# A change to a kernel

A Trainium2 kernel in raw Bass. Each change is traced through the code before it is run; then its result is given, and at the end why.

## The inputs

From the reference program:

~~~python
D_MODEL = 1024
BATCH = 1
SEQ = 512
DEPTH = 2
HEAD_DIM = 64
GROUP_HEADS = 4
GROUP_WIDTH = GROUP_HEADS * HEAD_DIM
N_MIXERS = 4
MIX_WIDTH = N_MIXERS * GROUP_WIDTH
DIFF_HALF = HEAD_DIM // 2
MLSTM_CHUNK = 64
MLSTM_CONV = 4
HGRN_KEY = 64
HGRN_CHUNK = 16
NSA_KV_DIM = HEAD_DIM
CMP_LEN = 32
CMP_STRIDE = 16
SEL_BLOCK = 64
SEL_TOPK = 16
WINDOW = 512
Q_BLOCK = 128
N_GROUPS = 4
EXPERTS_PER_GROUP = 8
TOPK_IN_GROUP = 2
D_EXPERT = 256
EPS = 1e-6
NEG_INF = -1e30
LB_FLOOR = 1e-30
F32 = jnp.float32
IN_WIDTHS = (
    GROUP_WIDTH, GROUP_WIDTH, GROUP_WIDTH,
    GROUP_WIDTH, GROUP_WIDTH, GROUP_WIDTH, GROUP_HEADS, GROUP_HEADS, GROUP_WIDTH,
    GROUP_HEADS * HGRN_KEY, GROUP_HEADS * HGRN_KEY, GROUP_WIDTH, GROUP_WIDTH,
    GROUP_WIDTH, 6 * NSA_KV_DIM, 3 * GROUP_HEADS,
)
IN_COLS = sum(IN_WIDTHS)
kernel_name = "hymba_style_diffattn_mlstm_hgrn2_nsa_hmoe"
~~~

The reference program's inputs, by name, type and shape:

~~~text
x: float32 [1, 512, 1024]
norm_mix: float32 [2, 1024]
norm_ffn: float32 [2, 1024]
w_in: float32 [2, 1024, 3476]
w_out: float32 [2, 1024, 1024]
diff_q_gain: float32 [2, 32]
diff_k_gain: float32 [2, 32]
diff_lambda: float32 [2, 4, 32]
diff_sub_gain: float32 [2, 4, 64]
mlstm_conv: float32 [2, 4, 512]
mlstm_gate_bias: float32 [2, 2, 4]
mlstm_out_gain: float32 [2, 4, 64]
hgrn_lower_bounds: float32 [2, 256]
hgrn_out_gain: float32 [2, 4, 64]
nsa_cmp_pos: float32 [2, 2, 32, 64]
nsa_cmp_w1: float32 [2, 2, 2048, 64]
nsa_cmp_w2: float32 [2, 2, 64, 64]
nsa_q_gain: float32 [2, 64]
nsa_k_gain: float32 [2, 3, 64]
nsa_out_gain: float32 [2, 4, 64]
moe_w_group: float32 [2, 1024, 4]
moe_b_group: float32 [2, 4]
moe_w_expert: float32 [2, 1024, 32]
moe_b_expert: float32 [2, 32]
moe_w_gate: float32 [2, 4, 8, 1024, 256]
moe_w_up: float32 [2, 4, 8, 1024, 256]
moe_w_down: float32 [2, 4, 8, 256, 1024]
~~~

## The kernel

This version passes the check below. Parts that the changes do not touch are left out, as marked.

~~~python
import math
from contextlib import ExitStack
import numpy as np
import concourse.bass as bass
from concourse import mybir
F32 = mybir.dt.float32
I32 = mybir.dt.int32
ALU = mybir.AluOpType
ACT = mybir.ActivationFunctionType
AX = mybir.AxisListType
LAYERS, SEQ, DIM = 2, 512, 1024
P = 128
NC = SEQ // P
KD = DIM // P
# ... lines 15 to 18 left out
EPS = 1e-6
# ... lines 20 to 22 left out
EXPERTS, GROUPS, PER_GROUP, FF = 32, 4, 8, 256
# ... lines 24 to 46 left out
R_NK, R_BG, R_BE, R_LAM, RW = 0, 192, 196, 228, 356
C_NM, C_NF, C_CONV, C_POS, C_LB, C_GB, C_QK, C_OG, CW = 0, 8, 16, 32, 64, 68, 70, 75, 83
K_ID, K_LVL, K_CAUS, K_CMPB, K_CMPV, K_SEG, K_IOTA = (
    0, 128, 896, 1024, 1520, 1644, 2156)
K_SLOT, K_BLK, K_THR, K_UP, K_FOLD, K_T2, K_T4, K_HALF, K_OOB, K_MASK, K_WAIT, KW_ALL = (
# ... lines 52 to 70 left out
SLOTS = 64
BLOCKS = 48
TABW = BLOCKS + 4
OUTSIDE = 8192
# ... lines 75 to 81 stand in the diff
        if k + 1 < PAIRED // 2:
            out += [("S", i) for i in UNITS[k + 1]]
        elif k + 1 < len(UNITS) and (k + 1 - PAIRED // 2) % 2 == 0:
            out += [("S", UNITS[k + 1][0]), ("S", UNITS[k + 2][0])]
# ... lines 86 to 92 left out
def psum_plan():
    at, used, turn = {}, [0] * 8, {}
    rings = {"tiles": (0, 1, 2), "side": (3, 4, 5, 6, 7), "all": tuple(range(8))}
    def add(ring, key):
        banks = rings[ring]
        b = banks[turn.get(ring, 0) % len(banks)]
        turn[ring] = turn.get(ring, 0) + 1
        at[key] = (b, used[b])
        used[b] += 1
    ends = []
    for l in range(LAYERS):
# ... lines 104 to 131 left out
        for h in range(HEADS):
            add("side", (l, "mb", h))
            for s in range(NC):
                add("side", (l, "ms", h, s))
            add("side", (l, "mo", h))
        for k in range(KD):
            add("all", (l, "qk", k))
        for o in range(2):
            add("all", (l, "cs", o))
        for kind, i in attention_order():
            add("all", (l, kind, i))
        for k in YT_ORDER:
            add("all", (l, "yt", k))
# ... lines 145 to 153 stand in the diff
    return at, ends
class Steps:
    def __init__(self, eng, own):
        self.eng, self.own, self.n = eng, own, {}
    def count(self, ins, sem):
        ins.then_inc(sem, 1)
        self.n[id(sem)] = self.n.get(id(sem), 0) + 1
        return self.n[id(sem)]
    def then(self, ins, sem=None):
        sem = self.own if sem is None else sem
        self.eng.wait_ge(sem, self.count(ins, sem))
def build(nc, d, out):
    ctx = ExitStack()
    with ctx:
        def sb(name, shape, dt=F32):
            return ctx.enter_context(nc.sbuf_tensor(name, shape, dt))
        def sem(name):
            return ctx.enter_context(nc.semaphore(name))
        X = sb("X", [P, NC, DIM])
        K = sb("K", [P, KW_ALL])
        R = sb("R", [P, RW])
        C = sb("C", [P, CW])
        M = sb("area", [P, 43104])
        st = sb("stats", [P, ST])
        def area(a, shape):
            n = int(np.prod(shape))
            v = M[:, a:a + n]
            if len(shape) == 2:
                v = v.rearrange("p (a b) -> p a b", a=shape[0])
            if len(shape) == 3:
                v = v.rearrange("p (a b c) -> p a b c", a=shape[0], b=shape[1])
            return v
        tok = area(0, [NC, DIM])
        hT = area(39008, [KD, SEQ])
# ... lines 188 to 202 left out
        gA, gM, gMt = (area(a, [SEQ])[0:HEADS, :] for a in (37968, 38480, 34896))
        Vm = area(21584, [NC, HEADS, HD + 1])
        WT = area(22624, [2, 1280])
        D = area(33872, [2, SEQ])
        E = area(34896, [2, SEQ])
        b = area(25680, [2, SEQ])
        kk = area(26704, [2, SEQ])
        Xe = area(27728, [2, SEQ])
        qt = area(28752, [2, SEQ])
        kt = area(29776, [2, SEQ])
        kn = area(30800, [2, NC, P])
        A = area(31824, [HEADS, SEQ])
        St = M[:, 0:2048].rearrange("p (a v i) -> p a v i", a=2, v=HD)
        U = M[:, 2048:4096].rearrange("p (a v i) -> p a v i", a=2, v=HD)
        decay = M[:, 25680:27728].rearrange("p (a v i) -> p a v i", a=2, v=HD)
        ysq = area(0, [NC, GW])
        msq = area(25184, [NC, HD])
# ... lines 220 to 227 stand in the diff
        actT = area(12700, [2, P])
        rt = area(12956, [NC, 36])
        wr = area(13100, [KD, 36])
        rtmp = area(37968, [16 * EXPERTS])
        hots = area(38480, [NC, 2 * EXPERTS])
        hots8 = area(38480, [2 * NC, EXPERTS])
        rk = area(38736, [NC + 1, EXPERTS])
        nblk = area(38896, [EXPERTS])
        bend = area(38928, [EXPERTS])
        bst = area(38960, [EXPERTS])
        hg = area(21584, [2, 512])
# ... lines 239 to 244 left out
        selsum = area(24880, [NC, EXPERTS])
        tab = area(25008, [3, TABW])
        yc = area(25680, [NC, 2 * DIM])
        ident = K[:, K_ID:K_ID + P]
        caus = K[:, K_CAUS:K_CAUS + P]
        index = sb("index", [P, 2, 2], I32)
        psum = [ctx.enter_context(nc.psum_tensor(f"bank{i}", [P, 512], F32)) for i in range(8)]
        at, ends = psum_plan()
# ... lines 253 to 264 left out
        ms, rs = small(152), small(152)
# ... lines 266 to 277 left out
        group_logits = small(NC, GROUPS, PER_GROUP)
        rank, blk, quot = (small(2 * NC) for _ in range(3))
        ebf = small(TABW)
        which = small(2 * NC)
# ... lines 282 to 288 stand in the diff
        s = {n: sem(n) for n in names}
        full = [sem(f"bank_full{i}") for i in range(8)]
        free = [sem(f"bank_free{i}") for i in range(8)]
        x_in = [sem(f"x_in{c}") for c in range(NC)]
# ... lines 293 to 298 left out
        h_rows = nc.dram_tensor("h_rows", (2 * SEQ, 512), F32, kind="Internal").ap()
        y_rows = nc.dram_tensor("y_rows", (4 * SEQ, 512), F32, kind="Internal").ap()
        def take(eng, key):
            b, n = at[key]
            if n:
                eng.wait_ge(free[b], n)
            return psum[b]
        def filled(ins, key):
            ins.then_inc(full[at[key][0]], 1)
        def ready(eng, key):
            b, n = at[key]
            eng.wait_ge(full[b], n + 1)
            return psum[b]
        def release(ins, key):
            ins.then_inc(free[at[key][0]], 1)
        def copied(eng, key):
            b, n = at[key]
            eng.wait_ge(free[b], n + 1)
        def x_ready(eng, l, c=NC - 1):
            if l:
                eng.wait_ge(s["x_new"], NC * (l - 1) + c + 1)
            else:
                eng.wait_ge(x_in[c], 16)
        def pairs(eng, l):
            eng.wait_ge(s["route_ready"], l + 1)
# ... lines 324 to 355 left out
        def _(sp):
            for c in range(NC):
                sp.dma_start(X[:, c, :], d["x"][P * c:P * (c + 1), :]).then_inc(x_in[c], 16)
            sp.dma_start(K[:, :], d["constants"]).then_inc(s["const_in"], 16)
            def load_in(l, n):
# ... lines 361 to 372 left out
                sp.dma_start(wring[:, j % 2, :, 0:w], src).then_inc(w_in_sem[j % 2], 16)
            def gate_up(l, e, u, x, emptied):
                m = moe[l]
                if emptied is not None:
                    sp.wait_ge(m["gu_full"], emptied)
                i = slot(e, u)
                for j, name in enumerate(("moe_w_gate", "moe_w_up")):
                    sp.dma_start(wgu[i][:, j],
                                 d[name][l, x].rearrange("e (p k) f -> p (e k) f", p=P)).then_inc(m[f"gu_in{i}"], 16)
            def down(l, e, u, x, emptied):
                m = moe[l]
                if emptied is not None:
                    sp.wait_ge(m["y_full"], emptied)
                i = slot(e, u)
                sp.dma_start(wdn[i][:, :, :], d["moe_w_down"][l, x].rearrange("e (p k) f -> p (e k) f", p=P)) \
                    .then_inc(m[f"dn_in{i}"], 16)
# ... lines 389 to 404 stand in the diff
                    gate_up(l, e, e % 2, fixed(e), e - RING + 1)
                    if e > RING:
                        down(l, e - 1, (e - 1) % 2, fixed(e - 1), e - RING)
                down(l, PEEL - 1, 1, fixed(PEEL - 1), PEEL - RING)
                more = pairs(sp, l)
                with sp.Fori(0, more) as turn:
                    for u in range(2):
                        e = turn * 2 + (PEEL + u)
                        x = bass.ds(sp.value_load(ebt[0:1, bass.ds(e, 1)], min_val=0, max_val=EXPERTS - 1), 1)
                        emptied = sp.value_load(wait[0:1, bass.ds(e, 1)], min_val=PEEL - RING + 1, max_val=BLOCKS)
                        gate_up(l, e, u, x, emptied)
                        down(l, e, u, x, emptied)
                sp.wait_ge(m["y_full"], PEEL - 2)
# ... lines 418 to 420 left out
                for u in range(2):
                    sp.wait_ge(m[f"scatter{u}"], more * 16 + 8 * PEEL)
# ... lines 423 to 425 left out
            for l in range(LAYERS):
                if l:
                    x_ready(sp, l)
                sp.dma_start(R[:, :], d["rows"][l:l + 1, :].to_broadcast([P, RW])).then_inc(s["par_in"], 16)
                sp.dma_start(C[:, :], d["columns"][l]).then_inc(s["par_in"], 16)
                for n in range(LOADS):
                    if l == 0 or n >= 2:
                        load_in(l, n)
                    if n == 1:
                        for i in range(2):
                            sp.dma_start(w1[:, i], d["nsa_cmp_w1"][l, i].rearrange("(j p) m -> p j m", p=P)) \
                                .then_inc(s["w1_in"], 16)
                        sp.dma_start(w2[0:HD, :, :], d["nsa_cmp_w2"][l].rearrange("j k m -> k j m")) \
                            .then_inc(s["w1_in"], 16)
                    if n == 6:
                        ready(sp, (l, "ho", NC - 1, 1))
                        sp.dma_start(bias[:, :, :], d["alibi"].rearrange("p (n m) -> p n m", n=8)) \
                            .then_inc(s["bias_in"], 16)
                for k in range(KD):
                    ready(sp, (l, "yt", k))
                sp.dma_start(wr[:, :, 0:GROUPS], d["moe_w_group"][l].rearrange("(p k) n -> p k n", p=P)) \
                    .then_inc(s["wr_in"], 16)
                sp.dma_start(wr[:, :, GROUPS:], d["moe_w_expert"][l].rearrange("(p k) n -> p k n", p=P)) \
                    .then_inc(s["wr_in"], 16)
                load_first(l)
                sp.wait_ge(s["h2_ready"], l + 1)
# ... lines 452 to 457 stand in the diff
                sp.dma_start(out[P * c:P * (c + 1), :], X[:, c, :]).then_inc(s["out_done"], 16)
            sp.wait_ge(s["out_done"], 16 * NC)
        @block.tensor
        def _(pe):
            def to_channels(l, name, src):
                for k in range(KD):
                    turned(l, name, k, src[:, :, k * P:(k + 1) * P])
            def turned(l, name, k, src):
                t = take(pe, (l, name, k))
                for c in range(NC):
                    last = pe.transpose(t[:, c * P:(c + 1) * P], src[:, c, :], ident)
                filled(last, (l, name, k))
            def loaded(j):
                pe.wait_ge(w_in_sem[j % 2], 16 * (j // 2 + 1))
            def project(l, g, first, end):
# ... lines 473 to 487 left out
            def compress_hidden(l):
                pe.wait_ge(s["w1_in"], 48 * (l + 1))
# ... lines 490 to 607 left out
            def hgrn_updates(l):
                for hp in range(2):
                    copied(pe, (l, "hn", hp))
                for j in range(P // HB):
# ... lines 612 to 621 left out
                    filled(last, (l, "hu", j))
            def hgrn_out(l):
                pe.wait_ge(s["hq_in"], l + 1)
                pe.wait_ge(s["hst"], l + 1)
                for c in range(NC):
                    for o in range(2):
                        t = take(pe, (l, "ho", c, o))
                        for hp in range(2):
# ... lines 630 to 632 left out
                            for j in range(P // HB):
                                i = c * (P // HB) + j
                                last = pe.matmul(t[j * HB:(j + 1) * HB, hp * HD:(hp + 1) * HD],
                                                 qt[64 * o:64 * o + HD, hp, i * HB:(i + 1) * HB],
# ... lines 637 to 654 stand in the diff
                for i in range(2 * NC):
                    last = pe.matmul(t[:, 0:3 * TABW], oslot[:, i, :],
                                     oblk[:, i, :, :].rearrange("p a b -> p (a b)"),
                                     start=(i == 0), stop=(i == 2 * NC - 1))
                filled(last, (l, "rb"))
            def experts(l):
# ... lines 661 to 664 left out
                def turn_tokens(e, u):
# ... lines 666 to 668 left out
                    for k in range(4):
                        last = pe.transpose(psum[u][:, k * P:(k + 1) * P], hg[:, u, k * P:(k + 1) * P], ident)
                    last.then_inc(m["tr_full"], 1)
                def down(e, u, n):
                    static = isinstance(e, int)
                    pe.wait_ge(m["actT_ready"], e + 1)
                    i = slot(e, u)
                    pe.wait_ge(m[f"dn_in{i}"], n * 16)
                    if not static or e >= 2:
                        pe.wait_ge(m["y_copied"], e - 1)
                    for k in range(2):
                        for j in range(2):
                            last = pe.matmul(psum[6 + u][SLOTS * j:SLOTS * (j + 1), :],
                                             actT[:, u, SLOTS * k:SLOTS * (k + 1)],
                                             wdn[i][:, k, 512 * j:512 * (j + 1)], start=(k == 0), stop=(k == 1),
                                             tile_position=(0, SLOTS * j))
                    last.then_inc(m["y_full"], 1)
                def step(e, u, n):
# ... lines 687 to 704 left out
                    pe.wait_ge(s["const_in"], 16)
# ... lines 706 to 717 left out
            pe.wait_ge(s["const_in"], 16)
            for l in range(LAYERS):
                pe.wait_ge(s["h_ready"], l + 1)
# ... lines 721 to 773 left out
                copied(pe, (l, "cc", 1))
# ... lines 775 to 778 left out
                for k in range(KD):
                    copied(pe, (l, "yt", k))
                for j in range(2):
                    loaded(l * LOADS + len(W_IN) + j)
                for c in range(NC):
                    for j in range(2):
                        w = wring[:, (l * LOADS + len(W_IN) + j) % 2]
                        t = take(pe, (l, "wo", c, j))
                        for k in range(KD):
# ... lines 788 to 804 stand in the diff
        def _(pool):
# ... lines 806 to 811 stand in the diff
                    pool.tensor_copy(index[:, i, u:u + 1], table[:, bass.ds(e, 1)]).then_inc(m[sig], 1)
                    done = pool.to_reg(n)
                    pool.wait_ge(s["route_ready"], l + 1)
                    pool.wait_ge(m[sig], done)
                    return index[:, i, u:u + 1]
                def gather(e, u):
                    static = isinstance(e, int)
                    pool.wait_ge(s["route_ready"], l + 1)
# ... lines 820 to 822 left out
                    pool.indirect_dma_start(
                        out=hg[:, u, :], out_offset=None, in_=h_rows,
                        in_offset=bass.IndirectOffsetOnAxis(ap=at_row, axis=0),
                        bounds_check=last_h_row, oob_is_err=False).then_inc(m[f"gather{u}"], 16)
                def scatter(e, u):
                    static = isinstance(e, int)
                    pool.wait_ge(s["route_ready"], l + 1)
# ... lines 830 to 840 left out
                    gather(e, e)
                blocks(pool, more, step)
                for u in range(2):
                    scatter(more * 2 + (PEEL - 2 + u), u)
# ... lines 845 to 859 stand in the diff
            def evens(l, name, col):
                for k in range(0, KD, 2):
                    t = ready(act, (l, name, k))
                    release(act.activation(hT[:, k, :], t[:, :], ACT.Copy, scale=C[:, col + k:col + k + 1]),
                            (l, name, k))
            def qk_tiles(l, k):
                t = ready(act, (l, "qk", k))
                for where, gain in QK_COPIES[k]:
                    ins = act.activation(qk_tile(where), t[:, :], ACT.Copy, scale=gain_column(gain))
                release(ins, (l, "qk", k))
            def copies(l, g, first, end):
                for kind, a, n, what, c in TILES[g][first:end]:
                    key = ptile(l, g, kind, what, c)
                    t = ready(act, key)
                    if kind == "n":
                        ins = act.activation(Pn[:, c, what:what + n], t[:, 0:n], ACT.Copy)
                    elif what[0] == "m":
                        ins = act.activation(mraw[:, int(what[1]), 3:], t[:, :], ACT.Copy)
                    else:
                        ins = act.activation(hqf[:, int(what[1]), :], t[:, :], ACT.Copy)
# ... lines 880 to 882 left out
            def experts(l):
                m = moe[l]
                more = pairs(act, l)
                def outputs(e, u):
# ... lines 887 to 889 left out
                    act.activation(ysb[:, u, :], psum[6 + u][:, :], ACT.Copy).then_inc(m["y_copied"], 1)
                def step(e, u, _):
# ... lines 892 to 895 left out
                    act.activation(sil[:, u, :], psum[2 + u][0:SLOTS, 0:FF], ACT.Silu).then_inc(m["silu_done"], 1)
                    if e >= 1 if static else u:
                        outputs(e - 1, 1 - u)
                    if e == PEEL - 1 if static else u:
                        outputs(e, u)
# ... lines 901 to 907 stand in the diff
                copies(l, G_DQ, 0, 4)
                act.wait_ge(s["lam_d"], l + 1)
                act.activation(lam4, lam4, ACT.Exp).then_inc(s["lam_e"], 1)
# ... lines 911 to 913 left out
                for i in (2, 3):
                    copied(act, (l, "pt", f"g{i}"))
                act.activation(Xe[:, :, :], hqf[:, 2:4, :], ACT.Sigmoid).then_inc(s["hsig"], 1)
                act.activation(kk[:, :, :], hqf[:, 2:4, :], ACT.Sigmoid, scale=-1.0).then_inc(s["hsig"], 1)
                for j in range(2):
                    t = ready(act, (l, "ch", j))
                    sc.then(act.activation(posb[0:HD, j:j + 1], t[0:HD, NCMP:NCMP + 1], ACT.Copy))
                    release(act.activation(Hd[0:HD, j, :], t[0:HD, 0:NCMP], ACT.Gelu_apprx_tanh,
# ... lines 922 to 955 left out
                for j in range(P // HB):
                    t = ready(act, (l, "hu", j))[:, :].rearrange("p (a c v) -> p a v c", a=2, c=NC)
                    if j < P // HB - 1:
                        ins = act.activation(U[:, :, :, j + 1::4], t, ACT.Copy)
                    else:
                        ins = act.activation(U[:, :, :, 4::4], t[:, :, :, 0:NC - 1], ACT.Copy)
# ... lines 962 to 981 left out
                act.activation(gcol[:, 1], gcol[:, 1], ACT.Exp, scale=-1.0).then_inc(s["en_d"], 1)
                def head(h):
                    for c in range(NC):
# ... lines 985 to 992 left out
                        act.activation(E[:, c % 2, 0:n], D[:, c % 2, 0:n], ACT.Exp, scale=-1.0).then_inc(s["me"], 1)
# ... lines 994 to 1010 left out
                for k in range(len(UNITS) + 1):
                    for i in UNITS[k] if k < len(UNITS) else ():
                        n = (ITERS[i][1] + 1) * P
                        copied(act, (l, "S", i))
                        if i >= 4:
                            ready(act, (l, "T", UNIT_OF[i - 4]))
                        act.activation(prob[:, i % 4, 0:n], negS[:, i % 4, 0:n], ACT.Exp, scale=-1.0,
                                       bias=nmax[:, i:i + 1], accum_out=psumcol[:, i:i + 1]).then_inc(s["exp_done"], 1)
                    if k:
                        n = (ITERS[UNITS[k - 1][0]][1] + 1) * P
                        t = ready(act, (l, "T", k - 1))
                        if k >= 3:
                            ready(act, (l, "O", k - 3))
                        release(act.activation(probT[:, (k - 1) % 2, 0:n], t[:, 0:n], ACT.Copy), (l, "T", k - 1))
# ... lines 1025 to 1033 stand in the diff
                    act.activation(a, a, ACT.Exp).then_inc(s["rt_e"], 1)
                experts(l)
        @block.vector
        def _(dve):
            sv = Steps(dve, s["dve_own"])
            then = sv.then
# ... lines 1040 to 1056 stand in the diff
                    release(dve.tensor_scalar(hT[:, k, :], t[:, :], C[:, col + k:col + k + 1], None, ALU.mult),
                            (l, name, k))
            def qk_tiles(l, k):
                t = ready(dve, (l, "qk", k))
                for where, gain in QK_COPIES[k]:
                    ins = dve.tensor_scalar(qk_tile(where), t[:, :], gain_column(gain), None, ALU.mult)
                release(ins, (l, "qk", k))
            def masked_gains(l):
                dve.tensor_scalar(mgain[:, 0:4], K[:, K_MASK:K_MASK + 4], C[:, C_QK:C_QK + 1], HALF ** -0.5,
                                  ALU.mult, ALU.mult)
                then(dve.tensor_scalar(mgain[:, 4:5], C[:, C_QK + 2:C_QK + 3], HD ** -0.5, None, ALU.mult))
            def compress_inputs(l):
                key = (l, "pt", "kv")
                t = ready(dve, key)
                for j in range(2):
                    src = t[HD * j:HD * (j + 1), :]
                    dve.tensor_copy(kcT[0:HD, j, :], src)
                    ins = dve.tensor_copy(kcT[HD:P, j, 0:SEQ - 1], src[:, 1:])
                release(ins, key)
            def mul(o, a, c):
                return dve.tensor_tensor(o, a, c, ALU.mult)
# ... lines 1078 to 1088 left out
            def query_squares(l):
# ... lines 1090 to 1093 left out
                dve.tensor_scalar(ms[:, 64:96], ms[:, 64:96], 1.0 / HD, EPS, ALU.mult, ALU.add).then_inc(s["mean"], 1)
            def query_scale(l):
                dve.wait_ge(s["root"], ROOTS * l + 3)
# ... lines 1097 to 1102 left out
            def key_squares(l):
# ... lines 1104 to 1106 left out
                dve.tensor_scalar(ms[:, 96:104], ms[:, 96:104], 1.0 / HD, EPS, ALU.mult, ALU.add) \
                    .then_inc(s["mean"], 1)
            def key_scale(l):
                dve.wait_ge(s["root"], ROOTS * l + 4)
# ... lines 1111 to 1125 left out
            def compress_squares(l):
# ... lines 1127 to 1133 left out
                dve.tensor_scalar(ms[0:NCMP, 0:1], ms[0:NCMP, 0:1], 1.0 / HD, EPS, ALU.mult, ALU.add) \
                    .then_inc(s["mean"], 1)
# ... lines 1136 to 1177 left out
            def attend(l):
                dve.wait_ge(s["bias_in"], 16 * (l + 1))
                prob, negS = scratch(l)
                def negated(i):
# ... lines 1182 to 1186 left out
                    release(dve.tensor_tensor_reduce(
                        out=negS[:, i % 4, 0:n], in0=t[:, 0:n], in1=bias[:, MAPS[m][4], SEQ - n:SEQ],
                        scale=-1.0, scalar=3e38, op0=ALU.add, op1=ALU.min, accum_out=nmax[:, i:i + 1]),
                        (l, "S", i))
                def mix(i):
# ... lines 1192 to 1196 left out
                    dve.scalar_tensor_tensor(prob[:, i % 4, 0:n], prob[:, (i + 1) % 4, 0:n], f, prob[:, i % 4, 0:n],
                                             ALU.mult, ALU.add).then_inc(s["mixed"], 1)
                def outputs(u):
# ... lines 1200 to 1203 left out
                    dst = Y[head // 4][:, c, head % 4 * HD:(head % 4 + 1) * HD]
# ... lines 1205 to 1242 left out
            def gate_rows(l):
# ... lines 1244 to 1250 left out
                dve.scalar_tensor_tensor(gMt[:, :], gM[:, :], -1.0, gM[:, :], ALU.mult, ALU.min).then_inc(s["gate_a"], 1)
# ... lines 1252 to 1268 left out
            def mlstm_weights(l, h):
                mb = ready(dve, (l, "mb", h))
                def weights(c):
# ... lines 1272 to 1279 left out
                    mul(w[:, 0:P], w[:, 0:P], caus).then_inc(s["w_ready"], 1)
                for c in range(NC):
# ... lines 1282 to 1285 left out
                    ins = dve.tensor_scalar(D[:, c % 2, 0:n], mb[:, c * P:SEQ], gcol[:, 0, c, h:h + 1], 0.0,
                                            ALU.subtract, ALU.max)
                    if c < NC - 1:
                        ins.then_inc(s["md"], 1)
# ... lines 1290 to 1331 left out
            def hgrn_gates(l):
# ... lines 1333 to 1342 left out
                dve.tensor_scalar(Xe[:, :, :], Xe[:, :, :], LN_SPLIT, 1.0, ALU.mult, ALU.min).then_inc(s["hF"], 1)
                dve.wait_ge(s["hF"], l + 1)
            def hgrn_levels(l):
# ... lines 1346 to 1361 left out
                for lev in range(1, LEVELS + 2):
# ... lines 1363 to 1383 left out
                    mul(kt[:, :, :], kk[:, :, :], Xe[:, :, :]).then_inc(s["hqk"], 1)
# ... lines 1385 to 1389 left out
                mul(qt[:, :, :], hqf[:, 0:2, :], qt[:, :, :]).then_inc(s["hq_in"], 1)
# ... lines 1391 to 1410 left out
            def hgrn_gated(l):
                dve.wait_ge(s["gsig"], 3 * l + 2)
                then(mul(Y[2], Y[2], Pn[:, :, CG:CG + GW]))
            def output_norms(l):
                dve.tensor_scalar(ms[:, 104:136], ms[:, 104:136], 1.0 / HD, EPS, ALU.mult, ALU.add) \
                    .then_inc(s["mean"], 1)
                copied(dve, (l, "O", len(UNITS) - 1))
                y_squares(l, 3)
                dve.tensor_scalar(ms[:, 136:152], ms[:, 136:152], 1.0 / HD, EPS, ALU.mult, ALU.add) \
                    .then_inc(s["mean"], 1)
                dve.wait_ge(s["root"], ROOTS * l + 5)
                then(dve.reciprocal(rs[:, 104:136], ms[:, 104:136]))
                then(dve.tensor_scalar(rs[:, 104:120], rs[:, 104:120], 1.0 - (0.8 - 0.6 * math.exp(-0.3 * l)), None,
                                       ALU.mult))
                y_scaled(0)
                y_scaled(1).then_inc(s["y_ready"], 1)
                dve.wait_ge(s["root"], ROOTS * l + 6)
                then(dve.reciprocal(rs[:, 136:152], ms[:, 136:152]))
# ... lines 1429 to 1438 stand in the diff
                def first_best(v, n, best, hot):
                    then(dve.tensor_reduce(best, v, AX.X, ALU.max))
                    then(dve.tensor_tensor(hot, v, col(best, n), ALU.is_equal))
                    then(mul(hot, hot, desc[:, :, PER_GROUP - n:].to_broadcast([P, NC, n])))
                    then(dve.tensor_reduce(rmark, hot, AX.X, ALU.max))
                    then(dve.tensor_tensor(hot, hot, col(rmark, n), ALU.is_equal))
                first_best(rt[:, :, 0:GROUPS], GROUPS, rbest, ghot)
                dve.tensor_tensor(rx[0], rt[:, :, 0:GROUPS], col(rbest, GROUPS), ALU.subtract).then_inc(s["rt_x"], 1)
                dve.wait_ge(s["rt_e"], 2 * l + 1)
                then(dve.tensor_reduce(gprob, rx[0], AX.X, ALU.add))
                then(dve.reciprocal(gprob, gprob))
                gh4 = ghot.rearrange("p c (g o) -> p c g o", o=1).to_broadcast([P, NC, GROUPS, PER_GROUP])
                then(mul(group_logits[:, :, :, :], rt[:, :, GROUPS:].rearrange("p c (g e) -> p c g e", g=GROUPS), gh4))
                then(dve.tensor_reduce(l8, group_logits[:, :, :, :].rearrange("p c g e -> p c e g"), AX.X, ALU.add))
                first_best(l8, PER_GROUP, rbest, hot1)
                then(dve.scalar_tensor_tensor(l8, hot1, -3e38, l8, ALU.mult, ALU.add))
# ... lines 1455 to 1466 left out
                dve.tensor_tensor(selsum[:, :, :], hots[:, :, 0:EXPERTS], hots[:, :, EXPERTS:], ALU.add) \
                    .then_inc(s["sel_ready"], 1)
                then(mul(oblk8, hots8[:, :, :], K[:, K_BLK:K_BLK + EXPERTS].rearrange("p (o e) -> p o e", o=1)
                         .to_broadcast([P, 2 * NC, EXPERTS])))
                then(dve.tensor_reduce(which, oblk8, AX.X, ALU.add))
                t = ready(dve, (l, "rk"))
                release(dve.tensor_copy(rk[:, :, :].rearrange("p a b -> p (a b)"), t[:, 0:(NC + 1) * EXPERTS]),
                        (l, "rk"))
                copied(dve, (l, "rk"))
                thr = K[:, K_THR + 1:K_THR + 8].rearrange("p (o n) -> p o n", o=1)
                def up(v, n):
                    return v.rearrange("p (a o) -> p a o", o=1).to_broadcast([v.shape[0], v.shape[1], n])
                cmp = rtmp[:, 0:7 * EXPERTS].rearrange("p (a b) -> p a b", b=7)
                then(dve.tensor_tensor(cmp, up(rk[:, NC, :], 7), thr.to_broadcast([P, EXPERTS, 7]), ALU.is_gt))
                then(dve.tensor_reduce(nblk, cmp, AX.X, ALU.add))
                then(dve.tensor_tensor_scan(bend, K[:, K_IOTA + PER_GROUP - 1:K_IOTA + PER_GROUP]
                                            .to_broadcast([P, EXPERTS]), nblk, 0.0, ALU.mult, ALU.add))
                then(dve.tensor_tensor(bst, bend, nblk, ALU.subtract))
                then(dve.scalar_tensor_tensor(bst, bst, float(EXPERTS - 1), K[:, K_BLK:K_BLK + EXPERTS],
# ... lines 1486 to 1493 stand in the diff
                then(dve.tensor_tensor(c8, up(rank, 7), thr.to_broadcast([P, 8, 7]), ALU.is_ge))
                then(dve.tensor_reduce(quot, c8, AX.X, ALU.add))
                dve.tensor_tensor(which, which, quot, ALU.add)
                then(dve.scalar_tensor_tensor(blk, quot, 1.0, blk, ALU.min, ALU.mult))
                then(dve.tensor_tensor(blk, blk, which, ALU.add))
                then(dve.scalar_tensor_tensor(rank, quot, -float(SLOTS), rank, ALU.mult, ALU.add))
                dve.tensor_tensor(oslot[:, :, :], K[:, K_SLOT:K_SLOT + P].rearrange("p (o n) -> p o n", o=1)
                                  .to_broadcast([P, 8, P]), up(rank, P), ALU.is_equal)
                then(dve.tensor_tensor(oblk[:, :, 2, :], K[:, K_BLK:K_BLK + TABW].rearrange("p (o n) -> p o n", o=1)
                                       .to_broadcast([P, 8, TABW]), up(blk, TABW), ALU.is_equal))
                mul(oblk[:, :, 0, :], oblk[:, :, 2, :], up(K[:, K_T2:K_T2 + 8], TABW))
                mul(oblk[:, :, 1, :], oblk[:, :, 2, :], up(K[:, K_T4:K_T4 + 8], TABW)).then_inc(s["ob_ready"], 1)
                more = BLOCKS - EXPERTS
                eb = rtmp[0:1, 0:more * EXPERTS].rearrange("p (b e) -> p b e", e=EXPERTS)
                be = bend[0:1, :]
                then(dve.tensor_tensor(eb, be.rearrange("p (o e) -> p o e", o=1).to_broadcast([1, more, EXPERTS]),
# ... lines 1510 to 1517 left out
                dve.tensor_copy(wait, K[0:1, K_WAIT:K_WAIT + TABW])
# ... lines 1519 to 1529 left out
                dve.tensor_copy(si, tab[:, 1, :]).then_inc(s["route_ready"], 1)
            def experts(l):
# ... lines 1532 to 1543 left out
                def step(e, u, _):
# ... lines 1545 to 1548 left out
                    mul(act_rows[:, u, :], sil[:, u, :], psum[2 + u][SLOTS:P, 0:FF]).then_inc(m["act_ready"], 1)
# ... lines 1550 to 1552 left out
                    dve.tensor_copy(actT[:, u, :], psum[4 + u][:, 0:P]).then_inc(m["actT_ready"], 1)
                tokens(0, 0)
                blocks(dve, more, step)
                for c in range(NC):
                    dve.wait_ge(yc_in[c], 16 * (l + 1))
                    for j, w in enumerate((gprob, rx[1])):
                        ins = dve.scalar_tensor_tensor(X[:, c, :], yc[:, c, DIM * j:DIM * (j + 1)], w[:, c:c + 1],
                                                       X[:, c, :], ALU.mult, ALU.add)
                        if j == 0:
                            then(ins)
                    ins.then_inc(s["x_new"], 1)
            dve.wait_ge(s["const_in"], 16)
# ... lines 1565 to 1571 stand in the diff
                masked_gains(l)
                differential_lambda_exponents(l)
                lower_bound_exponents(l)
                compress_inputs(l)
# ... lines 1576 to 1580 left out
                copied(dve, (l, "ho", NC - 1, 1))
# ... lines 1582 to 1586 left out
                copied(dve, (l, "gc"))
# ... lines 1588 to 1601 left out
                for k in range(1, KD, 2):
# ... lines 1603 to 1605 left out
                output_norms(l)
                odds(l, "yt", C_OG)
                for c in range(NC):
                    for j in range(2):
# ... lines 1610 to 1617 stand in the diff
          "moe_w_gate", "moe_w_up", "moe_w_down"]
def _constants():
    p = np.arange(P)
    k = np.zeros((P, KW_ALL), np.float32)
# ... lines 1622 to 1692 left out
~~~

## The check

Each version is built for the chip and then run in the instruction-level simulator with its race detector on. The run must end, and the outputs must be finite and agree with the reference within bounds. A version can fail by a data race, a semaphore race, a deadlock, NaN or inf, wrong values, a read of memory that it has not written, or a refusal by the build. The simulator fills memory that was never written with NaN and refuses most reads of bytes that still belong to an earlier tile.

## Change 1, to the kernel above

~~~diff
--- before.py
+++ after.py
@@ -75,7 +75,7 @@
 PEEL = 32
 RING = 6
 WOFF = [0, 512, 896, 1152]
-ROOTS = 7
+ROOTS = 10
 def attention_order():
     out = []
     for k in range(-1, len(UNITS) + 2):
@@ -145,9 +145,11 @@
         for c in range(NC):
             for j in range(2):
                 add("all", (l, "wo", c, j))
-        for k in range(KD):
-            add("all", (l, "h2", k))
-        add("all", (l, "rt"))
+            for b in (c - 1, c) if c == NC - 1 else (c - 1,) if c else ():
+                for i in range(2):
+                    add("all", (l, "h2", b, i))
+                if b == 1:
+                    add("all", (l, "rt"))
         add("all", (l, "rk"))
         add("all", (l, "rb"))
         ends.append(tuple(used))
@@ -220,8 +222,8 @@
         Y = [Pn[:, :, a:a + GW] for a in Y_AT]
         wgu = [area(a, [2, KD, FF]) for a in (0, 6144, 25680, 31824, 39008, 17488)]
         wdn = [area(a, [2, DIM]) for a in (4096, 10240, 29776, 35920, 13392, 15440)]
-        h2n = area(17488, [NC, DIM])
-        waste = area(21584, [NC, DIM])
+        h2n = area(31824, [NC, DIM])
+        h2T = area(21584, [KD, SEQ])
         gi = area(12288, [TABW]).bitcast(I32)
         si = area(12340, [TABW]).bitcast(I32)
         ebt = area(12392, [TABW])[0:1, :].bitcast(I32)
@@ -282,7 +284,7 @@
         wait = small(TABW)[0:1, :].bitcast(I32)
         oblk8 = small(2 * NC, EXPERTS)
         assert at_st[0] <= ST
-        names = """h2_ready h2_out sel_ready ob_ready route_ready x_new const_in par_in w1_in bias_in wr_in out_done
+        names = """wr_ready hg_zero rows_scale h2_ready h2_out sel_ready ob_ready route_ready x_new const_in par_in w1_in bias_in wr_in out_done
             act_own dve_own ss mean root h_ready qkn_ready ck_n cs_x cs_e cs_p mixed gsig exp_done
             lam_d lam_e conv_m silu_m gate_a gate_b gate_r en_d vm_ready md me w_ready
             lb_a lb_b hsig hF hln hx he hqk hst hq_in u_zero y_ready rt_x rt_e""".split()
@@ -389,16 +391,18 @@
             def fixed(e):
                 return slice(e, e + 1)
             def load_first(l):
-                for e in range(4):
+                for e in range(3):
                     gate_up(l, e, e % 2, fixed(e), None)
                     down(l, e, e % 2, fixed(e), None)
+                down(l, 3, 1, fixed(3), None)
             def load_second(l):
-                down(l, 4, 0, fixed(4), None)
-                down(l, 5, 1, fixed(5), None)
-                ready(sp, (l, "rt"))
-                gate_up(l, 4, 0, fixed(4), None)
+                ready(sp, (l, "wo", NC - 1, 1))
+                for e in (4, 5):
+                    gate_up(l, e, e % 2, fixed(e), None)
+                    down(l, e, e % 2, fixed(e), None)
+            def load_third(l):
                 sp.wait_ge(s["h2_out"], 16 * (l + 1))
-                gate_up(l, 5, 1, fixed(5), None)
+                gate_up(l, 3, 1, fixed(3), None)
             def load_experts(l):
                 m = moe[l]
                 for e in range(RING, PEEL):
@@ -452,6 +456,7 @@
                 sp.dma_start(h_rows.rearrange("(c p t) n -> p c (t n)", p=P, t=2), h2n[:, :, :]) \
                     .then_inc(s["h2_out"], 16)
                 load_second(l)
+                load_third(l)
                 load_experts(l)
             for c in range(NC):
                 x_ready(sp, LAYERS, c)
@@ -637,18 +642,40 @@
                                                  St[64 * o:64 * o + HD, hp, :, i],
                                                  start=False, stop=True, tile_position=(64 * o, j * HB))
                         filled(last, (l, "ho", c, o))
+            def router_rows(l, c):
+                for j in range(2):
+                    copied(pe, (l, "wo", c, j))
+                for i in range(2):
+                    t = take(pe, (l, "h2", c, i))
+                    for k in range(4):
+                        last = pe.transpose(t[:, k * P:(k + 1) * P], X[:, c, 4 * i + k::KD], ident)
+                    filled(last, (l, "h2", c, i))
+                if c == 1:
+                    take(pe, (l, "rt"))
+            def router(l, c):
+                t = psum[at[(l, "rt")][0]]
+                pe.wait_ge(s["wr_ready"], l + 1)
+                for i in range(2):
+                    copied(pe, (l, "h2", c, i))
+                for k in range(KD):
+                    last = pe.matmul(t[:, 36 * c:36 * c + 36], h2T[:, k, c * P:(c + 1) * P], wr[:, k, :],
+                                     start=(k == 0), stop=(k == KD - 1))
+                if c == NC - 1:
+                    filled(last, (l, "rt"))
             def route(l):
                 t = take(pe, (l, "rk"))
                 pe.wait_ge(s["sel_ready"], l + 1)
                 one = K[:, K_IOTA + PER_GROUP - 1:K_IOTA + PER_GROUP].to_broadcast([P, P])
-                for c in range(NC + 1):
-                    before = min(c, NC)
-                    for i in range(before):
-                        last = pe.matmul(t[:, EXPERTS * c:EXPERTS * (c + 1)], one, selsum[:, i, :],
-                                         start=(i == 0), stop=(c == NC and i == NC - 1))
-                    if c < NC:
-                        last = pe.matmul(t[:, EXPERTS * c:EXPERTS * (c + 1)], K[:, K_UP:K_UP + P], selsum[:, c, :],
-                                         start=(c == 0), stop=True)
+                def counts(c, n):
+                    return t[:, EXPERTS * c:EXPERTS * (c + n)]
+                pe.matmul(counts(0, 1), K[:, K_UP:K_UP + P], selsum[:, 0, :], start=True, stop=True)
+                pe.matmul(counts(1, NC), one, selsum[:, 0, :].rearrange("p (o e) -> p o e", o=1)
+                          .to_broadcast([P, NC, EXPERTS]), start=True, stop=False)
+                for i in range(1, NC):
+                    last = pe.matmul(counts(i + 1, NC - i), one, selsum[:, i, :].rearrange("p (o e) -> p o e", o=1)
+                                     .to_broadcast([P, NC - i, EXPERTS]), start=False, stop=False)
+                last = pe.matmul(counts(1, NC - 1), K[:, K_UP:K_UP + P], selsum[:, 1:, :].rearrange("p c e -> p (c e)"),
+                                 start=False, stop=True)
                 filled(last, (l, "rk"))
                 t = take(pe, (l, "rb"))
                 pe.wait_ge(s["ob_ready"], l + 1)
@@ -788,17 +815,13 @@
                             last = pe.matmul(t[:, :], hT[:, k, c * P:(c + 1) * P], w[:, k, :],
                                              start=(k == 0), stop=(k == KD - 1))
                         filled(last, (l, "wo", c, j))
-                pe.wait_ge(s["h2_ready"], l + 1)
-                to_channels(l, "h2", h2n)
-                for k in range(KD):
-                    copied(pe, (l, "h2", k))
-                pe.wait_ge(s["wr_in"], 32 * (l + 1))
-                t = take(pe, (l, "rt"))
-                for c in range(NC):
-                    for k in range(KD):
-                        last = pe.matmul(t[:, 36 * c:36 * c + 36], hT[:, k, c * P:(c + 1) * P], wr[:, k, :],
-                                         start=(k == 0), stop=(k == KD - 1))
-                filled(last, (l, "rt"))
+                    if c:
+                        router_rows(l, c - 1)
+                    if c > 1:
+                        router(l, c - 2)
+                router_rows(l, NC - 1)
+                router(l, NC - 2)
+                router(l, NC - 1)
                 route(l)
                 experts(l)
         @block.gpsimd
@@ -806,6 +829,9 @@
             last_h_row, last_y_row = pool.to_reg(2 * SEQ - 1), pool.to_reg(4 * SEQ - 1)
             for l in range(LAYERS):
                 m = moe[l]
+                ready(pool, (l, "rt"))
+                pool.memset(hg[:, :, :], 0.0).then_inc(s["hg_zero"], 1)
+                pool.wait_ge(s["hg_zero"], l + 1)
                 more = pairs(pool, l)
                 pool.wait_ge(s["h2_out"], 16 * (l + 1))
                 def column(table, i, e, u, sig, n):
@@ -845,15 +871,23 @@
         @block.scalar
         def _(act):
             sc = Steps(act, s["act_own"])
-            def squares(l, first):
+            def squares(l):
                 for c in range(NC):
-                    if first:
-                        x_ready(act, l, c)
-                    else:
-                        for j in range(2):
-                            copied(act, (l, "wo", c, j))
-                    act.activation((tok if first else waste)[:, c, :], X[:, c, :], ACT.Square,
-                                   accum_out=ms[:, c:c + 1]).then_inc(s["ss"], 1)
+                    x_ready(act, l, c)
+                    act.activation(tok[:, c, :], X[:, c, :], ACT.Square, accum_out=ms[:, c:c + 1]).then_inc(s["ss"], 1)
+            def rows_norm(l, c):
+                for j in range(2):
+                    copied(act, (l, "wo", c, j))
+                act.activation(h2n[:, c, :], X[:, c, :], ACT.Square, accum_out=ms[:, c:c + 1]).then_inc(s["ss"], 1)
+                t = ready(act, (l, "h2", c, 0))
+                release(act.activation(h2T[:, 0:4, c * P:(c + 1) * P], t[:, :].rearrange("p (k n) -> p k n", k=4),
+                                       ACT.Copy), (l, "h2", c, 0))
+                root(l, 6 + c, ms[:, c:c + 1])
+                act.wait_ge(s["rows_scale"], NC * l + c + 1)
+                ins = act.activation(h2n[:, c, :].rearrange("p (k q) -> p k q", k=KD),
+                                     X[:, c, :].rearrange("p (q k) -> p k q", k=KD), ACT.Copy, scale=rs[:, c:c + 1])
+                if c == NC - 1:
+                    ins.then_inc(s["h2_ready"], 1)
             def root(l, u, a):
                 act.wait_ge(s["mean"], ROOTS * l + u + 1)
                 act.activation(a, a, ACT.Sqrt).then_inc(s["root"], 1)
@@ -901,7 +935,7 @@
                 blocks(act, more, step)
             act.wait_ge(s["const_in"], 16)
             for l in range(LAYERS):
-                squares(l, True)
+                squares(l)
                 root(l, 0, ms[:, 0:NC])
                 act.wait_ge(s["par_in"], 32 * (l + 1))
                 evens(l, "ht", C_NM)
@@ -1025,9 +1059,8 @@
                 root(l, 4, ms[:, 104:136])
                 root(l, 5, ms[:, 136:152])
                 evens(l, "yt", C_OG)
-                squares(l, False)
-                root(l, 6, ms[:, 0:NC])
-                evens(l, "h2", C_NF)
+                for c in range(NC):
+                    rows_norm(l, c)
                 for i in range(2):
                     act.wait_ge(s["rt_x"], 2 * l + i + 1)
                     a = rx[i]
@@ -1040,17 +1073,22 @@
             def inv_root(l, u, a):
                 dve.wait_ge(s["root"], ROOTS * l + u + 1)
                 then(dve.reciprocal(rs[:a.shape[0], 0:a.shape[1]], a))
-            def normalise(l, u, dst, sig):
-                dve.wait_ge(s["ss"], NC * (2 * l + (u == 6) + 1))
+            def normalise(l):
+                dve.wait_ge(s["ss"], NC * (2 * l + 1))
                 dve.tensor_scalar(ms[:, 0:NC], ms[:, 0:NC], 1.0 / DIM, EPS, ALU.mult, ALU.add).then_inc(s["mean"], 1)
-                inv_root(l, u, ms[:, 0:NC])
+                inv_root(l, 0, ms[:, 0:NC])
                 for c in range(NC):
-                    x = X[:, c, :]
-                    if u == 6:
-                        x = x.rearrange("p (q k) -> p k q", k=KD)
-                    ins = dve.tensor_scalar(dst[:, c, :] if u == 0 else dst[:, c, :].rearrange("p (k q) -> p k q", k=KD),
-                                            x, rs[:, c:c + 1], None, ALU.mult)
-                ins.then_inc(sig, 1)
+                    ins = dve.tensor_scalar(tok[:, c, :], X[:, c, :], rs[:, c:c + 1], None, ALU.mult)
+                ins.then_inc(s["h_ready"], 1)
+            def rows_norm(l, c):
+                t = ready(dve, (l, "h2", c, 1))
+                release(dve.tensor_copy(h2T[:, 4:8, c * P:(c + 1) * P], t[:, :].rearrange("p (k n) -> p k n", k=4)),
+                        (l, "h2", c, 1))
+                a = ms[:, c:c + 1]
+                dve.wait_ge(s["ss"], NC * (2 * l + 1) + c + 1)
+                dve.tensor_scalar(a, a, 1.0 / DIM, EPS, ALU.mult, ALU.add).then_inc(s["mean"], 1)
+                dve.wait_ge(s["root"], ROOTS * l + 7 + c)
+                dve.reciprocal(rs[:, c:c + 1], a).then_inc(s["rows_scale"], 1)
             def odds(l, name, col):
                 for k in range(1, KD, 2):
                     t = ready(dve, (l, name, k))
@@ -1429,10 +1467,12 @@
                 y_scaled(3).then_inc(s["y_ready"], 1)
             def route(l):
                 t = ready(dve, (l, "rt"))
-                release(dve.tensor_tensor(rt[:, :, :], t[:, 0:36 * NC].rearrange("p (c n) -> p c n", c=NC),
-                                          R[:, R_BG:R_BG + 36].rearrange("p (o n) -> p o n", o=1)
-                                          .to_broadcast([P, NC, 36]), ALU.add), (l, "rt"))
+                dve.wait_ge(s["rows_scale"], NC * (l + 1))
+                release(mul(rt[:, :, :], t[:, 0:36 * NC].rearrange("p (c n) -> p c n", c=NC),
+                            rs[:, 0:NC].rearrange("p (c o) -> p c o", o=1).to_broadcast([P, NC, 36])), (l, "rt"))
                 copied(dve, (l, "rt"))
+                then(dve.tensor_tensor(rt[:, :, :], rt[:, :, :], R[:, R_BG:R_BG + 36].rearrange("p (o n) -> p o n", o=1)
+                                       .to_broadcast([P, NC, 36]), ALU.add))
                 desc = K[:, K_IOTA:K_IOTA + PER_GROUP].rearrange("p (o n) -> p o n", o=1)
                 def col(v, n):
                     return v.rearrange("p (c o) -> p c o", o=1).to_broadcast([P, NC, n])
@@ -1486,8 +1526,8 @@
                                               ALU.add, ALU.subtract))
                 for i in range(2):
                     last = mul(oslot[:, i::2, 0:EXPERTS], hots8[:, i::2, :], rk[:, 0:NC, :])
-                mul(oblk8, hots8[:, :, :], bst.rearrange("p (o e) -> p o e", o=1).to_broadcast([P, 2 * NC, EXPERTS]))
-                then(dve.memset(hg[:, :, :], 0.0))
+                then(mul(oblk8, hots8[:, :, :], bst.rearrange("p (o e) -> p o e", o=1)
+                         .to_broadcast([P, 2 * NC, EXPERTS])))
                 dve.tensor_reduce(rank, oslot[:, :, 0:EXPERTS], AX.X, ALU.add)
                 then(dve.tensor_reduce(blk, oblk8, AX.X, ALU.add))
                 c8 = rtmp[:, 0:56].rearrange("p (a b) -> p a b", b=7)
@@ -1565,7 +1605,7 @@
             for l in range(LAYERS):
                 for c in range(NC):
                     x_ready(dve, l, c)
-                normalise(l, 0, tok, s["h_ready"])
+                normalise(l)
                 dve.wait_ge(s["par_in"], 32 * (l + 1))
                 odds(l, "ht", C_NM)
                 dve.memset(mraw[:, :, 0:3], 0.0)
@@ -1610,8 +1650,13 @@
                         t = ready(dve, (l, "wo", c, j))
                         x = X[:, c, 512 * j:512 * j + 512]
                         release(dve.tensor_tensor(x, x, t[:, :], ALU.add), (l, "wo", c, j))
-                normalise(l, 6, h2n, s["h2_ready"])
-                odds(l, "h2", C_NF)
+                    if c == 0:
+                        dve.wait_ge(s["wr_in"], 32 * (l + 1))
+                        mul(wr[:, :, :], wr[:, :, :], C[:, C_NF:C_NF + KD].rearrange("p (k o) -> p k o", o=1)
+                            .to_broadcast([P, KD, 36])).then_inc(s["wr_ready"], 1)
+                    else:
+                        rows_norm(l, c - 1)
+                rows_norm(l, NC - 1)
                 route(l)
                 experts(l)
 _NAMED = ["x", "w_in", "w_out", "nsa_cmp_w1", "nsa_cmp_w2", "moe_w_group", "moe_w_expert",
~~~

### Trace

1. The hunks in order.
- `ROOTS` goes from 7 to 10: `root` and `mean` thresholds.
- `psum_plan`: 8 `h2` keys `(l,"h2",b,i)` are interleaved with `wo`, and `rt` follows `h2` of block 1.
- Areas: `h2n` at 31824..35920, `h2T` at 21584..25680, `waste` gone.
- Three new semaphores: `wr_ready`, `hg_zero`, `rows_scale`.
- SP: `load_first` without gate_up 3, `load_second` behind the last `wo`, `load_third` behind `h2_out`.
- PE: `router_rows`, `router`, and `route` with widened matmuls into `rk`.
- Pool: memset of `hg` after `rt`.
- ACT: `rows_norm` writes `h2T[:,0:4]`, `h2n` and `ms`.
- DVE: `rows_norm` writes `h2T[:,4:8]` and `rs`, `wr` is scaled in place, the `rt` scale and bias are split, and the `hg` memset is removed.

2. Root counts. ACT calls `root(l, 6 + c, ...)` for c = 0..3, so u runs 6..9 and a layer has 10. For c=0 it waits `mean >= 10l+7`; DVE waits `root >= 10l+7+c`. For c=3 both are 10l+10. One DVE `tensor_scalar` gives one `mean` each. `ss` gets 4 in `squares` and 4 in `rows_norm`; DVE waits `NC*(2*l+1)+c+1`, which is 5..8 in layer 0 and 13..16 in layer 1. The `normalise` wait is 4, then 12. All agree.

3. PSUM plan against PE order. Number the keys of the "all" ring from wo00: wo00 0, wo01 1, wo10 2, wo11 3, h2(0,0) 4, h2(0,1) 5, wo20 6, wo21 7, h2(1,0) 8, h2(1,1) 9, rt 10, wo30 11, wo31 12, h2(2,0) 13, h2(2,1) 14, h2(3,0) 15, h2(3,1) 16, rk 17, rb 18. PE issues wo1*, rows 0, wo2*, rows 1, `take rt`, router 0, wo3*, rows 2, router 1, rows 3, router 2, router 3. That is the same order per bank. `rt` sits in relative bank 2 with wo10 before it and rb after it, so its late `filled` displaces no other count. The layer total is unchanged at 8+8+3.

4. Do the takes form a cycle? At c=1, PE needs wo00 and wo01 released; DVE does that before anything else. DVE then waits `wr_in`, whose DMAs SP issues after the `yt` fills, with no wait on DVE in between. DVE frees wo10 and wo11 before `rows_norm(0)`, which waits for h2(0,1) full; PE fills that without `rt`. ACT squares block 0, copies h2(0,0), then waits `mean`; DVE raises it after `ss`. ACT next needs `rows_scale`, which follows `root`. At c=2, h2(1,0) needs wo00 free, h2(1,1) wo01, and rt wo10: all freed. At c=3, wo31 needs h2(0,0), freed by ACT; h2(3,1) needs h2(1,0); rk needs h2(1,1); rb needs rt. Every edge points backwards.

5. Do the router groups spoil each other in one bank? Each block starts with `start=(k == 0)` on its own 36 columns. The Trainium skill's PSUM page says that such a matmul clears bits over the whole bank and quadrants but leaves data. The groups run one after another, so a finished group's columns keep their values. No other engine reads that bank until `filled` at c=3, so there is no bank collision either.

6. The `rk` matmuls. Column block 0 gets UP·s0. The second start covers 32..160 and clears block 0's bits, with block 0 complete. Then i=1 adds to blocks 2..4, i=2 to 3..4, i=3 to 4. The last adds UP·s1..s3 to blocks 1..3. Block 2 is s0+s1 plus UP·s2, and block 4 is s0+s1+s2+s3: the old sums. All bits of 32..160 are set by the second start matmul, so later ones accumulate. Block 4 never sees `stop=True` on its own columns; that page says `last_mm` has no observable effect on hardware. The moving operand is [P,4,32] with a step of 0 against a [P,128] output, 128 columns on both sides and inside one bank. Element counts match; a stricter shape rule in the builder is not visible.

7. Memory of `h2n`, 31824..35920. It is exactly `wgu[3]`. The earlier version loaded `wgu[3]` there after the `yt` fills, so attention data is dead then. ACT writes after `copied` of wo, later than those fills. Now `load_first` skips gate_up 3, but issues down 3 at 35920..37968: disjoint. `load_third` waits `h2_out >= 16*(l+1)` before gate_up 3, so the DMA source has been read. Closed.

8. Memory of `h2T`, 21584..25680. Could `wring` lie there while PE still reads it for later blocks? Its definition is left out. It holds 2·8·512 = 8192 columns. During the `wo` matmuls the old ACT wrote 21584..24656 for blocks 0..2, and `load_first` wrote 0..12288 and 25680..37968. The remaining room that fits, beside `hT` at 39008 and `rt`/`wr` up to 13388, is 13392..21584. `h2T` begins at its end. `hg`, `selsum` and `tab` lie inside `h2T`, but are written only after `rt` is full, when PE has finished all reads.

9. `load_second` writes `wgu[4]` at 39008 over `hT`, `wgu[5]` at 17488, and `wdn[4]`, `wdn[5]` at 13392..17488. SP has waited `h2_ready` and wo(3,1) full, so PE has ended its reads of `hT` and the ring. `h2` no longer goes through `hT`.

10. `X` against PE and ACT. `router_rows` waits `copied` for both halves of block c; ACT does too. DVE then adds into other blocks only. The next DVE write of the same block is in `experts`, after `h2_ready`, `h2_out`, the gathers and `yc_in`, so ACT's read precedes it. `X[:, c, 4*i+k::KD]` gives 128 elements, channels 8q+(4i+k). `wr` is loaded as `(p k) n`, channel 8p+k, and is scaled by `C_NF+k`: same layout. ACT's `(q k) -> k q` reproduces the old `h2n`.

11. Same-engine hazards. ACT's Square writes `h2n[c]` and its Copy rewrites it; between them lies ss → mean → root → rows_scale, each waited. The Copy reads `rs` after `rows_scale >= 4l+c+1`. `h2_ready` is on the last Copy alone; the three earlier Copies precede it on the strictly FIFO ScalarE queue. The waits for the next block's root and `rows_scale` are on later ACT instructions, so this closes on ACT's in-order completion, as `normalise` relied on for DVE.

12. Router result. DVE waits `rows_scale >= 4(l+1)`, multiplies `rt` by `rs`, releases, waits `copied`, then adds the bias with `then`. (X·gain·W)·rs + bias equals the old expression. `mul` has one PSUM input. PE waits `wr_ready`, which follows the `wr_in` wait of 32(l+1).

13. The removed DVE memset carried a wait for `oslot` and `oblk8`. Now `then(mul(oblk8...))` carries it, before both reductions. Pool waits `rt` full, zeroes `hg` and waits `hg_zero >= l+1`, before any gather. `hg` ends at 22608; the only other DVE areas printed there, `selsum` and `tab`, start at 24880. The areas of `oslot` and `oblk` are left out, but DVE formerly zeroed `hg` between writing and reading `oslot`, so `oslot` does not share bytes with it.

14. Ranking. No certain fault appears. The riskiest new access is the write of `h2T` while PE still multiplies `wo` blocks; its sources close with `copied`, and its bytes lie beyond the ring. Next is the write of `h2n` over `wgu[3]`, closed by `sp.wait_ge(s["h2_out"], 16 * (l + 1))`. What remains is the broadcast moving operand in `route`. The forecast is a pass.

Verdict before the run: it passes the check (chance of passing: 84 in 100).

### Result

The version passed the check. It also gave the right result on a Trainium2 chip.

## Why change 1 passed

A near version failed with a data race:

~~~text
RaceCondition: Single-core race (core 0)
READ(area) without proper synchronization with prior op WRITE(area) which is DVE instruction #639, but this READ is only synchronized with DVE instructions through #638.
Prior Instruction I-10497 : DVE TensorTensor wait:S[dve_own]>=221 out=[dt.float32@area_set+22608:[[43104, 128], [256, 4], [1, 32]]] in=[dt.float32@area_set+38480:[[43104, 128], [64, 4], [1, 32]], dt.float32@area_set+38736:[[43104, 128], [1, 128]]] op=AluOpType.mult 
Current Instruction I-10500 : DVE TensorReduce out=[dt.float32@stats_set+1184:[[1760, 128], [1, 8]]] in=[dt.float32@area_set+22608:[[43104, 128], [128, 8], [1, 32]]] op=AluOpType.add axis=AxisListType.X 
~~~

From that version to this one:

~~~diff
--- before.py
+++ after.py
@@ -1527,5 +1527,6 @@
                 for i in range(2):
                     last = mul(oslot[:, i::2, 0:EXPERTS], hots8[:, i::2, :], rk[:, 0:NC, :])
-                mul(oblk8, hots8[:, :, :], bst.rearrange("p (o e) -> p o e", o=1).to_broadcast([P, 2 * NC, EXPERTS]))
+                then(mul(oblk8, hots8[:, :, :], bst.rearrange("p (o e) -> p o e", o=1)
+                         .to_broadcast([P, 2 * NC, EXPERTS])))
                 dve.tensor_reduce(rank, oslot[:, :, 0:EXPERTS], AX.X, ALU.add)
                 then(dve.tensor_reduce(blk, oblk8, AX.X, ALU.add))
~~~

The easiest place to break was DVE `route`. The old `then(dve.memset(hg[:, :, :], 0.0))` sat between the writes of `oslot` and `oblk8` and their reductions, so its wait also covered those writes. Moving the memset to Pool removes that wait. The new `then(mul(oblk8, ...))` makes DVE wait for the last of the three multiplies before `dve.tensor_reduce(rank, oslot...)`; the earlier two complete before it.

The near version has the bare `mul(oblk8, ...)`. Its message names I-10497, a multiply writing at 22608 with step 256: the i = 0 trip into `oslot[:, i::2, 0:EXPERTS]`. I-10500 is the `rank` reduction, synchronized only through DVE #638 while the write is #639. The only hunk between the versions restores that wait.

The rule fits the message: a read after a write on VectorE needs a wait or an explicit drain between them, and the Trainium skill's VectorE page agrees that the DRAIN after every op does not make it safe. The memset itself is ordered by `ready(pool, (l, "rt"))` and the `hg_zero` wait before the gathers.

The trace in hindsight. The forecast was right. Step 13 decided it: the wait lost with the memset is carried by `then(mul(oblk8...))`, ahead of both reductions. One claim there is false: "the only other DVE areas printed there, `selsum` and `tab`, start at 24880". `WT` starts at 22624, and DVE writes `h2T[:, 4:8]` from 21584 + 2048 = 23632. Neither reaches `hg`, which ends at 22608. `tab` itself starts at 25008, and the step also leaves out `Vm`, which is printed at 21584, the start of `hg`. Step 13 inferred that `oslot` is clear of `hg`; the message confirms it, at 22608. Step 8 placed the ring by inference from left-out lines. The pass settles, in the simulator, the doubt about the broadcast moving operand in `route`, and the chip result was right too. Step 14 ranked `h2T` riskiest and did not list the lost wait.

To carry over. When an instruction with an attached wait is removed from a VectorE sequence or moved to another engine, list the earlier unwaited reads and writes that this wait also covered, and check that another wait or an explicit drain stands before the first access that conflicts with them: here, the first read of the written bytes.
